# A change to a kernel

A Trainium2 kernel in raw Bass. Each change is traced through the code before it is run; then its result is given, and at the end why.

## The inputs

From the reference program:

~~~python
D_MODEL = 1024
BATCH = 1
SEQ = 512
DEPTH = 2
DEC_BATCH = 8
DEC_SEQ = 16
PAST_LEN = 1024
CHUNK = 64
HEAD_DIM = 64
H_RET = 6
H_SWA = 6
KV_SWA = 2
G_SWA = H_SWA // KV_SWA
H_CA = 4
MIX_WIDTH = (H_RET + H_SWA + H_CA) * HEAD_DIM
SWA_WINDOW = 128
SWA_PREV_CHUNKS = SWA_WINDOW // CHUNK
SWA_ROWS = SWA_PREV_CHUNKS * CHUNK
CA_PREV_CHUNKS = 8
CA_ROWS = CA_PREV_CHUNKS * CHUNK
REL_CLIP = 128
N_REL = 2 * REL_CLIP + 1
D_FF = 2816
CONV_W = 3
EPS = 1e-6
ROPE_BASE = 10000.0
NEG_INF = -1e30
SPLIT_HEADS = (H_RET, H_RET, H_RET, H_RET, H_SWA, KV_SWA, KV_SWA, H_CA, H_CA, H_CA)
SPLIT_SIZES = tuple(h * HEAD_DIM for h in SPLIT_HEADS)
IN_COLS = sum(SPLIT_SIZES)
kernel_name = "hybrid_streaming_encoder_step"
_drawn_inputs = setup_inputs
def setup_inputs(seed: int = 0) -> dict:
    key = jax.random.key(seed)
    ks = jax.random.split(key, 24)
    f32 = jnp.float32
    def nrm(k, shape, scale):
        return jax.random.normal(k, shape, f32) * scale
    swa_rows = min(SWA_ROWS, PAST_LEN)
    ca_rows = min(CA_ROWS, PAST_LEN)
    return {
        "x_prompt": nrm(ks[0], (BATCH, SEQ, D_MODEL), 1.0),
        "x_sample": nrm(ks[1], (DEC_BATCH, DEC_SEQ, D_MODEL), 1.0),
        "cache_swa_k": nrm(ks[2], (DEPTH, DEC_BATCH, swa_rows, KV_SWA, HEAD_DIM), 1.0),
        "cache_swa_v": nrm(ks[3], (DEPTH, DEC_BATCH, swa_rows, KV_SWA, HEAD_DIM), 1.0),
        "cache_ca_k": nrm(ks[4], (DEPTH, DEC_BATCH, ca_rows, H_CA, HEAD_DIM), 1.0),
        "cache_ca_v": nrm(ks[5], (DEPTH, DEC_BATCH, ca_rows, H_CA, HEAD_DIM), 1.0),
        "state_ret": nrm(ks[6], (DEPTH, DEC_BATCH, H_RET, HEAD_DIM, HEAD_DIM), 1.0),
        "state_ffn_conv": nrm(ks[7], (DEPTH, DEC_BATCH, CONV_W - 1, D_FF), 1.0),
        "w_in": nrm(ks[8], (DEPTH, D_MODEL, IN_COLS), D_MODEL ** -0.5),
        "w_out": nrm(ks[9], (DEPTH, MIX_WIDTH, D_MODEL), MIX_WIDTH ** -0.5),
        "attn_sinks": nrm(ks[10], (DEPTH, H_SWA), 0.5),
        "rel_bias_table": nrm(ks[11], (DEPTH, N_REL, H_CA), 0.1),
        "norm_mix": 1.0 + nrm(ks[12], (DEPTH, D_MODEL), 0.01),
        "norm_ffn": 1.0 + nrm(ks[13], (DEPTH, D_MODEL), 0.01),
        "w_gate": nrm(ks[14], (DEPTH, D_MODEL, D_FF), D_MODEL ** -0.5),
        "w_up": nrm(ks[15], (DEPTH, D_MODEL, D_FF), D_MODEL ** -0.5),
        "conv_w": nrm(ks[16], (DEPTH, CONV_W, D_FF), CONV_W ** -0.5),
        "conv_b": nrm(ks[17], (DEPTH, D_FF), 0.01),
        "w_down": nrm(ks[18], (DEPTH, D_FF, D_MODEL), D_FF ** -0.5),
        "norm_final": 1.0 + nrm(ks[19], (D_MODEL,), 0.01),
    }
def setup_inputs(seed=0):
    import zlib
    import numpy as np
    out = dict(_drawn_inputs(seed))
    spreads = {}
    factors = {'attn_sinks': 64.0,
     'rel_bias_table': 4.815,
     'norm_mix': 3.362,
     'norm_ffn': 4.892,
     'conv_b': 7.32,
     'norm_final': 32.353}
    for name, (base, spread) in spreads.items():
        noise = np.random.default_rng([zlib.crc32(name.encode()), seed]).standard_normal(out[name].shape)
        drawn = base * np.exp(spread * noise) if base else spread * noise
        out[name] = jnp.asarray(drawn.astype(out[name].dtype))
    for name, factor in factors.items():
        out[name] = (out[name] * factor).astype(out[name].dtype)
    return out
~~~

## The kernel

This version passes the check below. Parts that the changes do not touch are left out, as marked.

~~~python
import concourse.bass as bass
from concourse import mybir
from contextlib import ExitStack
F32 = mybir.dt.float32
F32R = mybir.dt.float32r
ALU = mybir.AluOpType
ACT = mybir.ActivationFunctionType
AX = mybir.AxisListType
DEPTH, D_MODEL, D_FF, HEAD_DIM = 2, 1024, 2816, 64
SEQ, STREAMS, STEP = 512, 8, 16
P = 128
PROMPT_BLOCKS = SEQ // P
BLOCKS = PROMPT_BLOCKS + 1
SAMPLE = PROMPT_BLOCKS
FRAMES = SEQ + STREAMS * STEP
HALF = FRAMES // 2
HALF_PROMPT, HALF_SAMPLE = SEQ // 2, STREAMS * STEP // 2
KT = D_MODEL // P
GRAIN = 64
H_RET, H_SWA, KV_SWA, G_SWA, H_CA = 6, 6, 2, 3, 4
SWA_CACHE, CA_CACHE = 128, 512
# ... lines 22 to 33 left out
GROUPS, FEATURES, FEATURE_UNIT = 4, 8, 16
# ... lines 35 to 44 left out
FFN_HALVES = 2
# ... lines 46 to 67 left out
class Signal:
    def __init__(self, sem, keys):
        self.sem, self.keys = sem, list(keys)
        self.place = {k: n + 1 for n, k in enumerate(self.keys)}
        self.sent = 0
    def done(self, instruction, key):
# ... lines 74 to 79 stand in the diff
          swa_kt, swa_v, ca_kt, ca_v, ret_state, conv_state, y_out, feat_out, tokv_out, ret_p_out, ret_s_out, conv_out,
          swa_kt_copy, swa_v_copy, ca_kt_copy, ca_v_copy):
    ctx = ExitStack()
    with ctx:
        def sb(name, shape, dt=F32, scope=ctx):
            return scope.enter_context(nc.sbuf_tensor(name, shape, dt))
        def sem(name):
            return ctx.enter_context(nc.semaphore(name))
        def signal(name, keys):
            return Signal(sem(name), keys)
        X = sb("X", [P, KT, FRAMES])
# ... lines 91 to 94 left out
        GAIN = sb("GAIN", [P, DEPTH, 2, KT])
        GAINF = sb("GAINF", [P, KT])
# ... lines 97 to 102 left out
        MEAN = sb("MEAN", [P, H_RET])
        ROOT = sb("ROOT", [GRAIN, 2, HALF // GRAIN])
        RSC = sb("RSC", [P, BLOCKS])
# ... lines 106 to 116 left out
        with ExitStack() as under:
            SQ = sb("SQ", [P, FRAMES], scope=under)
            ACC = sb("ACC", [P, FRAMES], scope=under)
# ... lines 120 to 122 left out
        RS = sb("RS", [P, FRAMES])
        with ExitStack() as ffn:
# ... lines 125 to 129 left out
            YT = sb("YT", [P, FRAMES], scope=ffn)
# ... lines 131 to 135 left out
        F = sb("F", [P, 8, FRAMES])
# ... lines 137 to 143 left out
        MS = sb("MS", [P, 5, P])
# ... lines 145 to 152 left out
        PSUM = ctx.enter_context(nc.psum_tensor("PSUM", [P, 8, 512], F32))
        def const(name):
            return CONST[:, _C[name][0]:_C[name][1]]
        IDENT, ONES = const("ident"), const("ones")
        WINDOW = const("window")
        raw_loaded = [sem(f"raw_loaded{s}") for s in range(2)]
        hi_ready = [sem(f"hi_ready{s}") for s in range(2)]
        lo_ready = [sem(f"lo_ready{s}") for s in range(2)]
        unit_used = [sem(f"unit_used{s}") for s in range(2)]
        const_loaded, once_loaded, gain_loaded = sem("const_loaded"), sem("once_loaded"), sem("gain_loaded")
        SP_X, ACT_X = (2, 3, 5, 7), (1, 4, 6)
        x_loaded = [sem(f"x_loaded{k}") for k in range(KT)]
        sinks_loaded = sem("sinks_loaded")
        ONCE = 16 * 2
        states_loaded, rel_loaded, rel_rows_loaded = sem("states_loaded"), sem("rel_loaded"), sem("rel_rows_loaded")
        swa_loaded, swa_values_loaded = sem("swa_loaded"), sem("swa_values_loaded")
        cak_loaded = [sem(f"cak_loaded{s}") for s in range(2)]
        cav_loaded = [sem(f"cav_loaded{s}") for s in range(2)]
        hist_loaded = sem("hist_loaded")
        copied, attention_stored, tails_stored, y_stored = (sem("copied"), sem("attention_stored"),
                                                            sem("tails_stored"), sem("y_stored"))
        STORES = 4
        state_stored = sem("state_stored")
# ... lines 176 to 181 stand in the diff
        normed_lo = signal("normed_lo", [(n, k) for n in NORMS for k in range(KT)])
        residual = sem("residual")
        RESIDUALS = KT * (1 + FFN_HALVES)
        grouped = signal("grouped", [(g, b) for g in range(GROUPS) for b in range(SAMPLE)])
        token_ready = signal("token_ready", [(g, b) for g in range(GROUPS) for b in range(BLOCKS)])
        in_copied = signal("in_copied", range(FEATURES))
# ... lines 188 to 269 left out
        def bank(key, width=512):
            return PSUM[:, (order[key] + FIRST_BANK) % 8, 0:width]
        sinks_negated = sem("sinks_negated")
# ... lines 273 to 291 left out
        pool_passed, sync_passed = sem("pool_passed"), sem("sync_passed")
        pads_zeroed, hist_placed = sem("pads_zeroed"), sem("hist_placed")
        gate_copied = sem("gate_copied")
        tails_kept = sem("tails_kept")
        tap_done, gelu_done, up_copied = sem("tap_done"), sem("gelu_done"), sem("up_copied")
        conv_step = sem("conv_step")
        product_done = sem("product_done")
        y_hi, y_lo = sem("y_hi"), sem("y_lo")
# ... lines 300 to 306 stand in the diff
        def unit_use(l, n, extra=0):
            return l * SLOT_USES + n // 2 + extra
        def product_wait(engine, l, n, extra=0):
            engine.wait_ge(unit_used[n % 2], CREDIT + unit_use(l, n, extra) + 1)
        def group_bank(g, b):
            return (GROUP_BANK[g] + b) % 8
        def group_wait(engine, l, g, b):
            if b < SAMPLE:
# ... lines 315 to 351 left out
        CA_WIDTH = CA_CACHE + STEP
# ... lines 353 to 361 left out
        def _(sp):
            def load_unit(l, n, source, extra=0, width=KT * P):
                s = n % 2
                sp.wait_ge(lo_ready[s], CREDIT + unit_use(l, n, extra))
                sp.dma_start(RAW[:, s, 0:width], source).then_inc(raw_loaded[s], 16)
            load_unit(0, 0, w_in[0, 0])
            for k in SP_X:
                sp.dma_start(X[:, k, :], x_in[:, k, :]).then_inc(x_loaded[k], 16)
            load_unit(0, 1, w_in[0, 1])
            for k in range(KT):
                sp.wait_ge(x_loaded[k], 16)
                nc.sync.sem_inc(residual, 1)
# ... lines 374 to 380 stand in the diff
                    load_unit(l, n, w_in[l, n, :, 0:unit_width(n)], width=unit_width(n))
                    if n == 10:
                        column_sums.wait(sp, l, "mix")
                        for b2 in range(2):
                            sp.dma_start(CAK[:, b2, :, :], ca_kt[l, b2]).then_inc(cak_loaded[b2], 16)
                    if n == 11:
                        for b2 in range(2):
                            sp.dma_start(CAV[:, b2, :, :], ca_v[l, b2]).then_inc(cav_loaded[b2], 16)
                rotary_step.wait(sp, l, (SAMPLE, 4))
                sp.dma_start(STAB[:, :], rel_rows[l]).then_inc(rel_rows_loaded, 16)
                ret_done.wait(sp, l, ("out", SAMPLE))
                sp.dma_start(TAB[:, :, :], rel[l]).then_inc(rel_loaded, 16)
                def load_keys(r):
                    att_done.wait(sp, l, ("cas scores", r - 1, 1))
                    for b2 in range(2):
                        sp.dma_start(CAK[:, b2, :, :], ca_kt[l, 2 * r + b2]).then_inc(cak_loaded[b2], 16)
                def load_values(r):
                    att_done.wait(sp, l, ("cas out", r - 1))
                    for b2 in range(2):
                        sp.dma_start(CAV[:, b2, :, :], ca_v[l, 2 * r + b2]).then_inc(cav_loaded[b2], 16)
                load_keys(1)
                load_keys(2)
                product_wait(sp, l, IN_UNITS - 1)
                sp.dma_start(SWK[:, :, :], swa_kt[l]).then_inc(swa_loaded, 16)
                load_values(1)
                load_keys(3)
                sp.dma_start(SWV[:, :, :], swa_v[l]).then_inc(swa_values_loaded, 16)
# ... lines 408 to 411 left out
                sp.wait_ge(attention_stored, 16 * STORES * (l + 1))
                sp.sem_inc(sync_passed, 1)
                sp.wait_ge(residual, l * RESIDUALS + KT + 1)
                sp.dma_start(HIST[:, :, :, :], conv_state[l]).then_inc(hist_loaded, 16)
                with sp.Fori(0, FFN_HALVES) as h:
                    with sp.Fori(0, FF_HALF) as f:
                        for j in range(2):
                            load_unit(l, FFN_UNIT + j, w_gu[l, h, f, j], extra=h * FFN_EXTRA + f)
                    with sp.Fori(0, KT) as m:
                        for j in range(2):
                            load_unit(l, DOWN_UNIT + j, w_down[l, h, m, j, :, 0:DOWN_SPLIT[j] * P],
# ... lines 423 to 436 stand in the diff
                    squares_step.done(nc.gpsimd.tensor_tensor((SQ if k else ACC)[:, :], X[:, k, :], X[:, k, :],
                                                              ALU.mult), (name, max(2 * k - 1, 0)))
                    if k:
                        squares_step.wait(pool, l, (name, 2 * k - 1))
                        squares_step.done(nc.gpsimd.tensor_tensor(ACC[:, :], ACC[:, :], SQ[:, :], ALU.add),
                                          (name, 2 * k))
            def rotate(l, b):
# ... lines 444 to 449 left out
                d0 = _C["decay"][0] + 12 * int(b == SAMPLE)
# ... lines 451 to 453 left out
                rotary_step.done(nc.gpsimd.tensor_tensor(a[:, :, 0:half], x[:, :, half:], table("sin", 0, half),
                                                         ALU.mult), (b, 0))
                rotary_step.done(nc.gpsimd.tensor_tensor(a[:, :, half:], x[:, :, 0:half], table("sin", half, half),
                                                         ALU.mult), (b, 1))
                rotary_step.wait(pool, l, (b, 1))
                rotary_step.done(nc.gpsimd.tensor_tensor(x, x, table("cos", 0, HEAD_DIM), ALU.mult), (b, 2))
                rotary_step.wait(pool, l, (b, 2))
                rotary_step.done(nc.gpsimd.tensor_tensor(x, x, a, ALU.add), (b, 3))
                rotary_step.wait(pool, l, (b, 3))
# ... lines 463 to 470 stand in the diff
                    rotate(l, b)
                zeroed.done(nc.gpsimd.memset(SPREAD[:, 0:H_RET * P], 0.0), "retention")
                ret_done.wait(pool, l, ("out", SAMPLE))
# ... lines 474 to 481 left out
                token_ready.wait(pool, l, (2, SAMPLE))
# ... lines 483 to 496 left out
                in_copied.wait(pool, l, FEATURES - 1)
                token_ready.wait(pool, l, (VALUES, SAMPLE))
                pool.dma_start(feat_out[l], F[:, :, :]).then_inc(attention_stored, 16)
# ... lines 500 to 510 left out
                def ffn_tile(t):
# ... lines 512 to 521 left out
                    nc.gpsimd.tensor_tensor(prompt_of(YT[:, :]), prompt_of(UT[:, :]),
                                            halves(CT[:, 0:SEQ]), ALU.mult).then_inc(product_done, 1)
                    ct_streams = bass.AP(tensor=CT[:, :].tensor, offset=CT[:, CONV_ROW:].offset,
                                         ap=[CT[:, :].ap[0], [4 * CONV_STREAM, 2], [CONV_STREAM, 4], [1, STEP]])
                    nc.gpsimd.tensor_tensor(
                        sample_of(YT[:, :]).rearrange("p a (b t) -> p a b t", t=STEP),
                        sample_of(UT[:, :]).rearrange("p a (b t) -> p a b t", t=STEP),
                        ct_streams, ALU.mult).then_inc(product_done, 1)
# ... lines 530 to 534 left out
                for out, src in ((swa_kt_copy, swa_kt), (swa_v_copy, swa_v)):
                    pool.dma_start(out[l], src[l]).then_inc(copied, 16)
                with pool.Fori(2 * STREAMS, FF_TILES) as t:
                    ffn_tile(t)
# ... lines 539 to 545 stand in the diff
        @block.scalar
        def _(act):
            def hi(l, n, extra=0, width=KT * P):
                s = n % 2
# ... lines 550 to 552 left out
                nc.scalar.activation(WH[:, s, 0:width], RAW[:, s, 0:width], ACT.Copy).then_inc(hi_ready[s], 1)
            def norm(l, name):
                column_sums.wait(act, l, name)
                if name == "mix":
                    nc.scalar.activation(RSC[:, :], PSUM[:, 7, 0:BLOCKS], ACT.Sqrt, bias=const("eps"),
                                         scale=1.0 / D_MODEL)
# ... lines 559 to 561 left out
            def norm_hi(l, name, which, first_residual, tiles=range(KT)):
                for k in tiles:
                    xh = norm_tile(name, k)[0]
                    act.wait_ge(residual, first_residual + k + 1 - KT)
                    normed_hi.done(nc.scalar.activation(xh, X[:, k, :], ACT.Copy,
                                                        scale=GAIN[:, bass.ds(l, 1), which, k:k + 1]
                                                        .rearrange("p a b -> p (a b)")), (name, k))
            def take_qk(l, b):
                turned.wait(act, l, b)
                cols = slice(P * b, P * b + P)
# ... lines 572 to 579 left out
            def take_group(l, g):
                for b in range(BLOCKS):
                    group_wait(act, l, g, b)
                    parts = ((0, 1, ACT.Copy), (1, 4, ACT.Silu)) if g == 2 else ((0, GROUP_WIDTH[g] // P, ACT.Copy),)
                    for first, end, function in parts:
                        last = nc.scalar.activation(T[:, b, 4 * g + first:4 * g + end, :],
                                                    PSUM[:, group_bank(g, b), P * first:P * end]
                                                    .rearrange("p (s n) -> p s n", n=P),
                                                    function, scale=RSC[:, b:b + 1])
# ... lines 589 to 632 left out
            def take_turns(l, u):
                kind, i = u
                for m, k in enumerate(turn_jobs(u)):
                    att_done.wait(act, l, k)
                    if kind == "swa":
                        count, _ = swa_keys(i)
# ... lines 639 to 647 left out
                        src, dst = bank(k, w), TURNED[:, i % 2, 512 * m:512 * m + w]
                    out_act.done(nc.scalar.activation(dst, src, ACT.Copy), k)
            act.dma_start(X[:, 0, :], x_in[:, 0, :]).then_inc(x_loaded[0], 16)
# ... lines 651 to 656 stand in the diff
            norm_hi(0, "mix", 0, KT, [1])
            hi(0, 1)
# ... lines 659 to 664 stand in the diff
            act.dma_start(GAINF[:, :], gain_final).then_inc(once_loaded, 16)
            act.dma_start(CONVP[:, :, :, :], conv_par).then_inc(once_loaded, 16)
# ... lines 667 to 672 stand in the diff
                        rstd_ready.wait(act, l, "mix columns")
                    for g in range(GROUPS):
                        if n == GROUP_UNIT[g] + KT // SLABS:
# ... lines 676 to 700 left out
                for b, a in MIX_JOBS:
                    att_done.wait(act, l, ("mix", b, a))
# ... lines 703 to 716 left out
                for h in range(FFN_HALVES):
                    with act.Fori(0, FF_HALF) as f:
# ... lines 719 to 726 left out
                        nc.scalar.activation(CT[:, :], GP[:, 2:], ACT.Copy, scale=par(2)).then_inc(tap_done, 1)
# ... lines 728 to 733 left out
                        nc.scalar.activation(YH[:, f, :], YT[:, :], ACT.Copy).then_inc(y_hi, 1)
                    following = h == FFN_HALVES - 1 and l < DEPTH - 1
                    for m in range(KT - 1):
                        for j in range(2):
                            hi(l, DOWN_UNIT + 2 + j, h * FFN_EXTRA + m, DOWN_SPLIT[j] * P)
                        if following:
                            norm_hi(l + 1, "mix", 0, (l + 1) * RESIDUALS + KT, [m])
                    if h < FFN_HALVES - 1:
                        for j in range(2):
                            hi(l, FFN_UNIT + j, FFN_EXTRA)
                    if following:
# ... lines 745 to 750 stand in the diff
                else:
                    act.wait_ge(half_added, DEPTH * FFN_HALVES)
                cols = slice(HALF * a, HALF * (a + 1))
                nc.scalar.activation(UT[:, cols], X[:, KT - 1, cols], ACT.Square).then_inc(last_square, 1)
            for a in range(2):
# ... lines 756 to 761 stand in the diff
                s = n % 2
                dve.wait_ge(hi_ready[s], unit_use(l, n, extra) + 1)
                nc.vector.tensor_tensor(WL[:, s, 0:width], RAW[:, s, 0:width], WH[:, s, 0:width].bitcast(F32),
                                        ALU.subtract).then_inc(lo_ready[s], 1)
            def reciprocal_root(l, name):
                root_ready.wait(dve, l, name)
                rstd_ready.done(nc.vector.reciprocal(RS[:, :], RS[:, :]), name)
            def norm_lo(l, name, which, first_residual, tiles=range(KT)):
                for k in tiles:
                    xh, xl = norm_tile(name, k)
                    dve.wait_ge(residual, first_residual + k + 1 - KT)
                    normed_hi.wait(dve, l, (name, k))
                    normed_lo.done(nc.vector.scalar_tensor_tensor(out=xl, in0=X[:, k, :],
# ... lines 775 to 798 left out
            def prompt_state(l, i):
                key = ("state", i)
                ret_done.wait(dve, l, key)
                for h2 in range(2):
                    rows, cols = slice(64 * h2, 64 * h2 + 64), slice(64 * h2, 64 * h2 + 64)
# ... lines 804 to 840 left out
            def spread_keys(l, h):
                if h == 3:
                    ret_done.wait(dve, l, ("out", SAMPLE))
# ... lines 844 to 861 left out
            def retention_variance(l):
                var = VAR[:, :, :].rearrange("p b h -> p (b h)")
                ret_stat.wait(dve, l, (SAMPLE, 4))
# ... lines 865 to 869 left out
            def retention_step(l, f):
# ... lines 871 to 882 left out
                if f == 5:
# ... lines 884 to 887 left out
                    in_copied.wait(dve, l, 1)
# ... lines 889 to 914 left out
            def place_swa_queries(l):
                zeroed.wait(dve, l, "swa queries")
                for g in range(G_SWA):
                    for kv in range(KV_SWA):
                        rows = slice(64 * kv, 64 * kv + 64)
                        c = (kv * G_SWA + g) * STEP
                        last = nc.vector.tensor_copy(QS[rows, :, c:c + STEP],
                                                     F[rows, SWA_Q + g, SEQ:].rearrange("p (b t) -> p b t", t=STEP))
                queries_spread.done(last, "swa")
            def take_scores(l, u):
                kind, i = u
                if kind == "swa":
                    count, w0 = swa_keys(i)
                    scores = PS[:, :].rearrange("p (h n) -> p h n", h=H_SWA)[:, :, w0:]
                    for k in score_jobs(u):
                        att_done.wait(dve, l, k)
                        _, _, kv, g = k
# ... lines 932 to 971 left out
                else:
                    p = sample_probs(i)
                    for a, k in enumerate(score_jobs(u)):
                        att_done.wait(dve, l, k)
                        cols = slice(CA_CACHE, CA_WIDTH) if a else slice(0, CA_CACHE)
# ... lines 977 to 1044 left out
            for l in range(DEPTH):
                for n in range(2, IN_UNITS):
                    lo(l, n, width=unit_width(n))
                    if n == 4:
                        root_ready.wait(dve, l, "mix")
# ... lines 1050 to 1052 left out
                    if n == 8:
                        states_zeroed.done(nc.vector.memset(SP[:, :, :, :], 0.0), "states")
                        rstd_ready.wait(dve, l, "mix")
                        states_zeroed.wait(dve, l, "states")
                    if n == 9 and l == 0:
                        dve.wait_ge(sinks_loaded, 32)
                        nc.vector.tensor_scalar(NSINK[:, :, :], SINK[:, :, :], -1.0, None, ALU.mult)\
                            .then_inc(sinks_negated, 1)
                        nc.vector.tensor_scalar(NSINKR[0:SWA_ROWS, :], SINKR[0:SWA_ROWS, :], -1.0, None, ALU.mult)\
                            .then_inc(sinks_negated, 1)
                        dve.wait_ge(sinks_negated, 2)
                    if 0 <= n - 1 - FEATURE_UNIT < FEATURES:
                        retention_step(l, n - 1 - FEATURE_UNIT)
# ... lines 1066 to 1073 stand in the diff
                    for v in ATT_UNITS[n + 3:n + 4]:
                        take_scores(l, v)
                    if n + 2 != SWA_SAMPLE:
# ... lines 1077 to 1082 stand in the diff
                    if n == CAS_BACK:
                        att_done.wait(dve, l, ("cas back",))
                        for h2 in range(2):
                            rows = slice(64 * h2, 64 * h2 + 64)
                            src = bank(("cas back",)).rearrange("p (b a h t) -> p h a b t", b=STREAMS, a=2, h=2)[rows, h2]
                            last = nc.vector.tensor_copy(MS[rows, 3:5, :].rearrange("p a (b t) -> p a b t", t=STEP), src)
                        take(l, ("cas back",), last)
                mixed_hi.wait(dve, l, "sample")
                mixed_sample_lo.done(nc.vector.tensor_tensor(mixed_cols(XNL, SAMPLE, 3, 5), MS[:, :, :],
                                                             mixed_cols(XNH, SAMPLE, 3, 5).bitcast(F32), ALU.subtract),
                                     "sample")
                for b, a in MIX_JOBS:
                    key, n = ("mix", b, a), 4 if b < SAMPLE else 3
# ... lines 1096 to 1099 left out
                for m in range(KT):
                    product_wait(dve, l, OUT_UNIT + m)
                    b = 2 * (m % 2)
                    nc.vector.tensor_tensor(halves(X[:, m, :]), PSUM[:, b:b + 2, 0:HALF], halves(X[:, m, :]), ALU.add)\
                        .then_inc(residual, 1)
# ... lines 1105 to 1113 left out
                for h in range(FFN_HALVES):
                    with dve.Fori(0, FF_HALF) as f:
# ... lines 1116 to 1125 left out
                        nc.vector.tensor_tensor(halves(GP[:, 2:CONV_ROW]), prompt_sums(0), prompt_of(RS[:, :]),
                                                ALU.mult).then_inc(gate_copied, 1)
                        nc.vector.tensor_tensor(streams[:, :, :, 2:], sample_sums(0)
                                                .rearrange("p a (b t) -> p a b t", t=STEP),
                                                sample_of(RS[:, :]).rearrange("p a (b t) -> p a b t", t=STEP),
                                                ALU.mult).then_inc(gate_copied, 1)
                        dve.wait_ge(tap_done, n + 1)
                        nc.vector.scalar_tensor_tensor(out=CT[:, :], in0=GP[:, 1:1 + CONV_OUT], scalar=par(1),
                                                       in1=CT[:, :], op0=ALU.mult, op1=ALU.add).then_inc(conv_step, 1)
                        dve.wait_ge(conv_step, CREDIT + 2 * n + 1)
                        nc.vector.scalar_tensor_tensor(out=CT[:, :], in0=GP[:, 0:CONV_OUT], scalar=par(0),
                                                       in1=CT[:, :], op0=ALU.mult, op1=ALU.add).then_inc(conv_step, 1)
# ... lines 1138 to 1145 left out
                    def add_down(m, parity):
# ... lines 1147 to 1149 left out
                        nc.vector.tensor_tensor(x, PSUM[:, b:b + 2, 0:HALF], x, ALU.add).then_inc(residual, 1)
# ... lines 1151 to 1164 left out
                    for a in range(2):
                        cols = slice(HALF * a, HALF * (a + 1))
                        if a:
                            product_wait(dve, l, DOWN_UNIT + 1, h * FFN_EXTRA + KT - 1)
                        nc.vector.tensor_tensor(X[:, KT - 1, cols], PSUM[:, 6 + a, 0:HALF], X[:, KT - 1, cols], ALU.add)\
                            .then_inc(residual if a else half_added, 1)
                    if h < FFN_HALVES - 1:
                        lo(l, FFN_UNIT + 1, FFN_EXTRA)
                    if following:
                        lo(l + 1, 1)
                        norm_lo(l + 1, "mix", 0, (l + 1) * RESIDUALS + KT, [KT - 1])
            diagonals = [RS[0:GRAIN, HALF * a:HALF * (a + 1)].rearrange("p (j n) -> p j n", n=GRAIN) for a in range(2)]
            shape = [GRAIN, HALF // GRAIN, GRAIN]
            for a in range(2):
# ... lines 1179 to 1181 left out
                nc.vector.tensor_tensor(diagonals[a], IDENT[0:GRAIN, 0:GRAIN].rearrange("p (o n) -> p o n", o=1)
                                        .to_broadcast(shape), spread(ROOT[:, a, :], shape), ALU.mult)\
                    .then_inc(final_diagonal, 1)
# ... lines 1185 to 1191 stand in the diff
        @block.tensor
        def _(pe):
            def product_by_half(l, n, parts, b, extra, tiles, first, half_done):
                s = n % 2
                pe.wait_ge(lo_ready[s], CREDIT + unit_use(l, n, extra) + 1)
                for a in range(2):
                    for k in range(tiles):
                        xh, xl = parts(first + k)
                        for w, x in ((WH, xh), (WH, xl), (WL, xh)):
                            last = nc.tensor.matmul(PSUM[:, b + a, 0:HALF], w[:, s, P * k:P * (k + 1)],
                                                    x[:, HALF * a:HALF * (a + 1)], start=False,
                                                    stop=k == tiles - 1 and w is WL)
# ... lines 1204 to 1225 left out
            def sum_columns(l, name):
                pe.wait_ge(const_loaded, 16)
                squares_step.wait(pe, l, (name, 2 * KT - 2))
                first = {"mix": 5, "ffn": 4}[name]
                if name == "mix":
                    for b in range(BLOCKS):
                        nc.tensor.matmul(PSUM[:, 7, b:b + 1], block_cols(ACC[:, :], b), ONES[:, 0:1],
                                         start=True, stop=True)
                for a in range(2):
                    last = nc.tensor.matmul(PSUM[:, first + a, 0:HALF], ONES, ACC[:, HALF * a:HALF * (a + 1)],
                                            start=True, stop=True)
# ... lines 1237 to 1243 stand in the diff
                    if b >= 3:
                        token_ready.wait(pe, l, (0, b - 3))
                elif g == 2:
# ... lines 1247 to 1285 left out
            def retention_scores(l, b):
                cols = slice(P * b, P * b + P)
# ... lines 1288 to 1307 left out
            def retention_out(l, b):
                sample = b == SAMPLE
                cols = slice(P * b, P * b + P)
# ... lines 1311 to 1316 left out
                else:
                    token_ready.wait(pe, l, (VALUES, SAMPLE))
# ... lines 1319 to 1335 left out
            def retention_sample_state(l, a):
# ... lines 1337 to 1339 left out
                else:
                    in_copied.wait(pe, l, FEATURES - 2)
# ... lines 1342 to 1349 left out
            def retention_step(l, f):
# ... lines 1351 to 1360 left out
                if f == 6:
                    ret_act.wait(pe, l, ("out", SAMPLE))
# ... lines 1363 to 1367 left out
            def scores(l, u):
                kind, i = u
                if kind == "swa":
                    count, w0 = swa_keys(i)
                    for g, n in ((0, 2), (2, 1)):
                        keys = [("swa scores", i, kv, g) for kv in range(KV_SWA)]
# ... lines 1374 to 1442 left out
            def outs(l, u):
                kind, i = u
                for a, key in enumerate(out_jobs(u)):
# ... lines 1446 to 1471 left out
                    else:
                        for b2 in range(2):
                            pe.wait_ge(cav_loaded[b2], 16 * (4 * l + i + 1))
                        for tb in range(5):
                            for b2 in range(2):
                                for pair in range(2):
                                    r0 = 32 * (2 * b2 + pair)
                                    c = P * tb + r0
                                    v = (CAV[:, b2, tb, P * pair:P * (pair + 1)] if tb < 4
                                         else T[:, SAMPLE, CA_V + pair, :])
                                    last = mm(bank(key, P)[r0:r0 + 32], TURNED[:, i % 2, c:c + 32], v, start=tb == 0, stop=tb == 4)
# ... lines 1483 to 1488 stand in the diff
                        token_products(l, g, kk, (lambda k: normed_lo.wait(pe, l, ("mix", k))) if g == 0 else None,
                                       sums=g == 0 and kk == 3)
                turn(l, 0)
                token_ready.wait(pe, l, (VALUES, 2))
                for f in range(FEATURES):
                    for e in range(f):
                        if FEATURE_BANK[e] == FEATURE_BANK[f] and FEATURE_BANK[f] not in FEATURE_BANK[e + 1:f]:
                            in_copied.wait(pe, l, e)
                    if FEATURE_BANK[f] == 6:
                        qk_ready.wait(pe, l, SAMPLE)
# ... lines 1499 to 1502 left out
                in_copied.wait(pe, l, FEATURES - 1)
# ... lines 1504 to 1528 left out
                def mixed_ready(k):
                    if k % 4 == 0:
                        out_dve.wait(pe, l, ("mix", SAMPLE, 0) if k == 0 else ("mix", SAMPLE - 1, 1))
                for m in range(KT):
                    if m >= 2:
                        pe.wait_ge(residual, l * RESIDUALS + KT + m - 1)
# ... lines 1535 to 1541 left out
                pe.wait_ge(residual, l * RESIDUALS + 2 * KT - 1)
                gate(0, 0, ready=lambda k: normed_lo.wait(pe, l, ("ffn", k)))
                sum_columns(l, "ffn")
                up(0, 0)
                for h in range(FFN_HALVES):
# ... lines 1547 to 1549 left out
                    with pe.Fori(0, KT // 2) as m2:
                        pe.wait_ge(y_lo, CREDIT + l * FF_TILES + h * FF_HALF + DOWN_SPLIT[0])
                        for j in range(2):
                            extra = h * FFN_EXTRA + 2 * m2 + j
                            b = 4 + 2 * j
                            pe.wait_ge(residual, l * RESIDUALS + KT + KT + KT * h + 2 * m2 + j - 1)
# ... lines 1556 to 1563 left out
            squares_step.wait(pe, DEPTH, ("mix", 2 * KT - 4))
            for a in range(2):
                pe.wait_ge(last_square, a + 1)
                for j in range(HALF // GRAIN):
                    c = HALF * a + GRAIN * j
                    nc.tensor.matmul(PSUM[0:GRAIN, a, j:j + 1], ACC[:, c:c + GRAIN], ONES[:, 0:1], start=True, stop=False)
                    last = nc.tensor.matmul(PSUM[0:GRAIN, a, j:j + 1], UT[:, c:c + GRAIN], ONES[:, 0:1],
                                            start=False, stop=True)
# ... lines 1572 to 1579 stand in the diff
    c = np.zeros((P, N_CONST), f32)
    p = np.arange(P)
    def put(name, value):
        c[:, _C[name][0]:_C[name][1]] = np.asarray(value, f32).reshape(P, -1)
# ... lines 1584 to 1608 left out
def kernel(x_prompt, x_sample, cache_swa_k, cache_swa_v, cache_ca_k, cache_ca_v, state_ret, state_ffn_conv, w_in,
# ... lines 1610 to 1613 left out
    L, S = DEPTH, STREAMS
# ... lines 1615 to 1617 left out
    def tiles(w, n):
# ... lines 1619 to 1709 left out
~~~

## The check

Each version is built for the chip and then run in the instruction-level simulator with its race detector on. The run must end, and the outputs must be finite and agree with the reference within bounds. A version can fail by a data race, a semaphore race, a deadlock, NaN or inf, wrong values, a read of memory that it has not written, or a refusal by the build. The simulator fills memory that was never written with NaN and refuses most reads of bytes that still belong to an earlier tile.

## Change 1, to the kernel above

~~~diff
--- before.py
+++ after.py
@@ -74,6 +74,10 @@
         assert self.keys[self.sent % len(self.keys)] == key, (self.keys[self.sent % len(self.keys)], key)
         self.sent += 1
         return instruction.then_inc(self.sem, 1)
+    def reach(self, instruction, key):
+        steps = self.place[key] - self.sent % len(self.keys)
+        self.sent += steps
+        return instruction.then_inc(self.sem, steps)
     def wait(self, engine, layer, key):
         engine.wait_ge(self.sem, layer * len(self.keys) + self.place[key])
 def build(nc, x_in, consts, w_in, w_out, w_gu, w_down, gains, gain_final, conv_par, sinks, sinks_rows, rel, rel_rows,
@@ -176,6 +180,7 @@
         NORMS = ("mix", "ffn")
         squares_step = signal("squares_step", [(n, k) for n in NORMS for k in range(2 * KT - 1)])
         column_sums = signal("column_sums", NORMS)
+        head_zeros, head_square, head_added = sem("head_zeros"), sem("head_square"), sem("head_added")
         root_ready = signal("root_ready", NORMS)
         rstd_ready = signal("rstd_ready", ("mix columns", "mix", "ffn"))
         normed_hi = signal("normed_hi", [(n, k) for n in NORMS for k in range(KT)])
@@ -300,7 +305,9 @@
         half_product, half_added = sem("half_product"), sem("half_added")
         last_square, final_sums, final_root = sem("last_square"), sem("final_sums"), sem("final_root")
         final_inverse, final_diagonal, final_rstd = sem("final_inverse"), sem("final_diagonal"), sem("final_rstd")
-        final_ready = sem("final_ready")
+        final_ready, final_copied, final_shared = sem("final_ready"), sem("final_copied"), sem("final_shared")
+        final_twin = sem("final_twin")
+        DVE_TILES, POOL_TILES = (0, 1, 2, 3, 7), (4, 5, 6)
         block = ctx.enter_context(nc.Block())
         def halves(ap):
             return ap.rearrange("p (a n) -> p a n", a=2)
@@ -374,7 +381,8 @@
             for l in range(DEPTH):
                 for n in range(2 if l else 0):
                     load_unit(l, n, w_in[l, n])
-                squares_step.wait(sp, l, ("mix", 0))
+                if l:
+                    squares_step.wait(sp, l, ("mix", 0))
                 sp.wait_ge(residual, l * RESIDUALS + KT)
                 sp.dma_start(ST[:, :, :, :], ret_state[l]).then_inc(states_loaded, 16)
                 for n in range(2, IN_UNITS):
@@ -423,14 +431,14 @@
                                       extra=h * FFN_EXTRA + m, width=DOWN_SPLIT[j] * P)
             for a in range(2):
                 cols = slice(HALF * a, HALF * (a + 1))
-                for k in range(0, KT, 2):
-                    sp.wait_ge(final_ready, KT * a + k + 2)
-                    sp.dma_start(y_out[:, k:k + 2, cols], X[:, k:k + 2, cols]).then_inc(y_stored, 16)
-            sp.wait_ge(y_stored, 16 * KT)
+                for k, n in ((0, 2), (2, 2), (7, 1)):
+                    sp.wait_ge(final_ready, len(DVE_TILES) * a + min(k + n, len(DVE_TILES)))
+                    sp.dma_start(y_out[:, k:k + n, cols], X[:, k:k + n, cols]).then_inc(y_stored, 16)
+            sp.wait_ge(y_stored, 16 * 8)
         @block.gpsimd
         def _(pool):
-            def squares(l, name, first_residual, tiles=KT):
-                for k in range(tiles):
+            def squares(l, name, first_residual, tiles=range(KT)):
+                for k in tiles:
                     pool.wait_ge(residual, first_residual + k + 1 - KT)
                     if k >= 1:
                         squares_step.wait(pool, l, (name, 2 * k - 2))
@@ -463,8 +471,18 @@
                 rotary_step.done(nc.gpsimd.tensor_tensor(x, x, decay, ALU.mult), (b, 4))
             for s in (tails_kept, product_done):
                 nc.gpsimd.sem_inc(s, CREDIT)
+            nc.gpsimd.memset(MS[:, :, :], 0.0).then_inc(head_zeros, 1)
+            normed_lo.wait(pool, 0, ("mix", KT - 1))
+            for k in range(1, KT - 1):
+                pool.wait_ge(head_square, k + 1)
+                if k > 1:
+                    pool.wait_ge(head_added, k - 1)
+                last = nc.gpsimd.tensor_tensor(ACC[:, :], F[:, 0, :] if k == 1 else ACC[:, :], F[:, k, :], ALU.add)
+                if k < KT - 2:
+                    last.then_inc(head_added, 1)
+            squares_step.reach(last, ("mix", 2 * KT - 4))
             with pool.Fori(0, DEPTH) as l:
-                squares(l, "mix", l * RESIDUALS + KT)
+                squares(l, "mix", l * RESIDUALS + KT, [KT - 1])
                 pool.wait_ge(const_loaded, 16)
                 for b in range(BLOCKS):
                     token_ready.wait(pool, l, (1, b))
@@ -539,7 +557,12 @@
                 pool.wait_ge(tails_kept, CREDIT + 2 * FF_TILES * (l + 1))
                 pool.dma_start(conv_out[l], TAIL[:, :, :]).then_inc(tails_stored, 16)
                 pool.wait_ge(tails_stored, 16 * (l + 1))
-            squares(DEPTH, "mix", DEPTH * RESIDUALS + KT, tiles=KT - 1)
+                squares(l + 1, "mix", (l + 1) * RESIDUALS + KT, range(KT - 1))
+            for a in range(2):
+                cols = slice(HALF * a, HALF * (a + 1))
+                pool.wait_ge(final_copied, len(POOL_TILES) + a + 1)
+                for k in POOL_TILES:
+                    nc.gpsimd.tensor_tensor(X[:, k, cols], X[:, k, cols], YT[:, cols], ALU.mult).then_inc(final_shared, 1)
             pool.wait_ge(copied, 16 * (2 * STREAMS + 2) * DEPTH)
             pool.wait_ge(attention_stored, 16 * STORES * DEPTH)
             pool.wait_ge(state_stored, 16 * DEPTH)
@@ -651,6 +674,11 @@
             act.dma_start(GAIN[:, :, :, :], gains).then_inc(gain_loaded, 16)
             for k in ACT_X:
                 act.dma_start(X[:, k, :], x_in[:, k, :]).then_inc(x_loaded[k], 16)
+            act.wait_ge(head_zeros, 1)
+            nc.scalar.activation(MEAN[:, 0:1], MS[:, 0, 0:1], ACT.Copy)
+            def head_squares(tiles):
+                for k in tiles:
+                    nc.scalar.activation(F[:, k, :], X[:, k, :], ACT.Square).then_inc(head_square, 1)
             act.wait_ge(gain_loaded, 16)
             norm_hi(0, "mix", 0, KT, [0])
             hi(0, 0)
@@ -659,6 +687,7 @@
             norm_hi(0, "mix", 0, KT, range(2, 4))
             act.dma_start(CONST[:, :], consts).then_inc(const_loaded, 16)
             norm_hi(0, "mix", 0, KT, range(4, KT))
+            head_squares(range(3))
             act.dma_start(SINK[:, :, :], bass.AP(tensor=sinks.tensor, offset=sinks.offset,
                                                  ap=[[0, P], [1, DEPTH * H_SWA]])).then_inc(sinks_loaded, 16)
             act.dma_start(SINKR[0:SWA_ROWS, :], sinks_rows).then_inc(sinks_loaded, 16)
@@ -667,6 +696,8 @@
             for l in range(DEPTH):
                 for n in range(2, IN_UNITS):
                     hi(l, n, width=unit_width(n))
+                    if l == 0 and n in (2, 3):
+                        head_squares(range(2 * n - 1, 2 * n + 1))
                     if n == 4:
                         act.wait_ge(const_loaded, 16)
                         norm(l, "mix")
@@ -745,6 +776,10 @@
                         for n in range(2):
                             hi(l + 1, n)
                         norm_hi(l + 1, "mix", 0, (l + 1) * RESIDUALS + KT, [KT - 1])
+            nc.scalar.activation(RSC[:, 0:1], ONES[:, 0:1], ACT.Sqrt)
+            for k in POOL_TILES:
+                squares_step.wait(act, DEPTH, ("mix", 2 * k))
+                nc.scalar.activation(X[:, k, :], X[:, k, :], ACT.Copy, scale=GAINF[:, k:k + 1]).then_inc(final_copied, 1)
             for a in range(2):
                 if a:
                     act.wait_ge(residual, DEPTH * RESIDUALS + KT)
@@ -756,6 +791,13 @@
                 act.wait_ge(final_sums, a + 1)
                 nc.scalar.activation(ROOT[:, a, :], PSUM[0:GRAIN, a, 0:HALF // GRAIN], ACT.Sqrt,
                                      bias=const("eps")[0:GRAIN], scale=1.0 / D_MODEL).then_inc(final_root, 1)
+            for a in range(2):
+                act.wait_ge(final_twin, a + 1)
+                nc.scalar.activation(YT[:, HALF * a:HALF * (a + 1)], PSUM[:, 4 + a, 0:HALF], ACT.Copy).then_inc(final_copied, 1)
+            for a in range(2):
+                cols = slice(HALF * a, HALF * (a + 1))
+                act.wait_ge(final_shared, len(POOL_TILES) * (a + 1))
+                act.dma_start(y_out[:, 4:7, cols], X[:, 4:7, cols]).then_inc(y_stored, 16)
         @block.vector
         def _(dve):
             def lo(l, n, extra=0, width=KT * P):
@@ -1066,8 +1108,6 @@
                 retention_step(l, FEATURES - 1)
                 take_scores(l, ATT_UNITS[2])
                 finish_retention(l)
-                in_copied.wait(dve, l, FEATURES - 2)
-                place_swa_queries(l)
                 for n, u in enumerate(ATT_UNITS):
                     if n + 2 == SWA_SAMPLE:
                         finish_probs(l, ATT_UNITS[n + 2])
@@ -1077,6 +1117,9 @@
                         for v in ATT_UNITS[n + 2:n + 3]:
                             finish_probs(l, v)
                     take_out(l, u)
+                    if n == 1:
+                        in_copied.wait(dve, l, FEATURES - 2)
+                        place_swa_queries(l)
                     if n == OUT_WEIGHTS:
                         for m in range(2):
                             lo(l, OUT_UNIT + m)
@@ -1185,7 +1228,7 @@
             for a in range(2):
                 cols = slice(HALF * a, HALF * (a + 1))
                 dve.wait_ge(final_rstd, a + 1)
-                for k in range(KT):
+                for k in DVE_TILES:
                     nc.vector.scalar_tensor_tensor(out=X[:, k, cols], in0=X[:, k, cols], scalar=GAINF[:, k:k + 1],
                                                    in1=PSUM[:, 2 + a, 0:HALF], op0=ALU.mult, op1=ALU.mult)\
                         .then_inc(final_ready, 1)
@@ -1237,7 +1280,8 @@
                 column_sums.done(last, name)
             def group_bank_free(l, g, b):
                 if g == 0:
-                    pe.wait_ge(residual, l * RESIDUALS + KT - 1)
+                    if b == SAMPLE:
+                        pe.wait_ge(residual, l * RESIDUALS + KT - 1)
                 elif g == 1:
                     if b == 0:
                         root_ready.wait(pe, l, "mix")
@@ -1483,6 +1527,9 @@
                     att_done.done(last, key)
             for s in unit_used:
                 nc.tensor.sem_inc(s, CREDIT)
+            pe.wait_ge(head_zeros, 1)
+            for _ in range(6):
+                nc.tensor.matmul(PSUM[:, 6, :], MS[:, 0, :], MS[:, 0:4, :].rearrange("p a n -> p (a n)"), start=True, stop=True)
             with pe.Fori(0, DEPTH) as l:
                 for g in range(GROUPS):
                     for kk in range(KT // SLABS):
@@ -1572,8 +1619,9 @@
                 last.then_inc(final_sums, 1)
             for a in range(2):
                 pe.wait_ge(final_diagonal, a + 1)
-                nc.tensor.matmul(PSUM[:, 2 + a, 0:HALF], ONES[0:GRAIN, :], RS[0:GRAIN, HALF * a:HALF * (a + 1)],
-                                 start=True, stop=True).then_inc(final_rstd, 1)
+                for b, done in ((2, final_rstd), (4, final_twin)):
+                    nc.tensor.matmul(PSUM[:, b + a, 0:HALF], ONES[0:GRAIN, :], RS[0:GRAIN, HALF * a:HALF * (a + 1)],
+                                     start=True, stop=True).then_inc(done, 1)
 def _constants():
     import numpy as np
     f32 = np.float32
~~~

### Trace

1. Hunks in order.
- `Signal.reach`: one increment of several steps.
- New semaphores `head_zeros`, `head_square`, `head_added`, `final_copied`, `final_shared`, `final_twin`; `DVE_TILES` (0,1,2,3,7), `POOL_TILES` (4,5,6).
- SP: the `squares_step ("mix", 0)` wait before the ST load is dropped for layer 0; stores become tiles 0-1, 2-3 and 7 per half.
- Pool: memset of MS; layer-0 adds of F[:, 0..6] into ACC; `squares` split into tile 7 at the loop head and tiles 0..6 at the loop end; final multiply of X[4..6] by YT.
- ACT: dummy write to MEAN; squares of X into F; dummy Sqrt into RSC[:, 0:1]; X[4..6] scaled by GAINF in place; PSUM banks 4, 5 copied to YT; stores of X[4:7].
- DVE: `place_swa_queries` moved to n == 1; final scaling over `DVE_TILES`.
- PE: the residual wait in `group_bank_free` kept only for b == SAMPLE; six warm-up matmuls into bank 6; twin matmuls into banks 4, 5.

2. `squares_step` counting. There are 30 keys, 15 per norm. `reach(last, ("mix", 12))` has place 13 and sent 0, so it adds 13. Tile 7 then emits keys 13 and 14, giving 15. The "ffn" keys bring 30. At the loop end tiles 0..6 emit keys 0..12, giving 43 after layer 0 and 73 after layer 1. The builder asserts see keys in order: 13, 14, ffn 0..14, then 30 % 30 = 0. Tile 7 of layer 1 waits for 30 + 13 = 43, which layer 0's end reaches. PE's final wait for (DEPTH, ("mix", 12)) is 73. The counts agree.

3. Head sums. ACT emits squares 0-2, then `range(3, 5)` at n = 2 and `range(5, 7)` at n = 3, so `head_square` reaches 7. Pool at k = 1 waits 2, at k = 6 waits 7. `head_added` is raised for k = 1..5, and k = 6 waits 5. Each add is chained to the previous one. X[:, k] for ACT's squares is covered by its `residual` waits in `norm_hi`, up to 8. Is the memset of MS complete before its readers? Both ACT and PE wait `head_zeros >= 1`. Later writes of F wait on PE feature products, which follow `sum_columns`, which waits for key ("mix", 14), after Pool's reads of F. ACC and SQ are in the scope `under`, so later buffers may share their bytes. The new adds come after `normed_lo ("mix", 7)`; which buffers alias them is in left-out lines.

4. Dropped SP wait for layer 0. ST is loaded after `residual >= 8`. In layer 0 no earlier reader of ST is printed, and SQ is first written at tile 7. ST's placement is left out, so nothing printed shows a conflict.

5. SP stores. For a = 0 the thresholds are min(2,5) = 2, min(4,5) = 4, min(8,5) = 5. For a = 1 they are 7, 9, 10. DVE order 0,1,2,3,7 matches these: tile 7 is the fifth increment. Six SP stores and two ACT stores give 8 × 16 = 128, equal to `16 * 8`.

6. In-place scaling of X[4..6] on ACT. For k = 4 the wait is 60 + 9 = 69, the add that follows Pool's square of X[4]; k = 6 waits 73. Pool's square waited `residual >= 48 + 8 + k + 1 - 8`, so DVE's last add to X[k] is also covered. `norm_hi` is not called after the last layer. GAINF was loaded with `once_loaded`, issued from ACT's own queue. Issue is not completion, and any ACT wait on `once_loaded` would sit in left-out lines; CONVP shares that semaphore and ACT reads `par(2)` in the FFN, so such a wait is needed there already. This cannot be closed further from the print.

7. `final_copied` is raised 1..3 by the scalings and 4, 5 by the YT copies. Pool waits 4 for a = 0 and 5 for a = 1, which covers both inputs. `final_shared` reaches 3 and 6, matching ACT's store waits. Is the old content of YT free? Its last readers are ACT's YH copy and the lo split, which PE awaited through `y_lo` before the down products that precede the final matmuls. YT is declared in the closed `ffn` scope, but the layer code already uses it by the same handle; YT[:, half] is written by ACT before Pool reads it. The result is X·gain·PSUM, the same product as on DVE.

8. Banks 4, 5. The twin matmuls follow `final_diagonal`, raised by DVE after its residual adds. The last DVE read of bank 4/5 is `add_down` for m = 6, and the `residual` count that covers it was awaited by Pool, then `squares_step` 73 by PE. DVE reads banks 2, 3 while ACT reads 4, 5, so the banks differ. Pool touches no PSUM.

9. Bank 6 warm-up. Output is [128, 512] fp32, one bank, with start and stop on each. The later writes to bank 6 are from PE, and the Trainium skill, PSUM — Partial Sum Buffer, states that matmuls start and complete in program order.

10. `group_bank_free` for g == 0. In layer 1, banks for b < 4 are now written with no residual wait. The down products use banks 4-5 and 6-7 only, and the first token products wait `normed_lo ("mix", k)` on DVE. GROUP_BANK is left out. If group 0 starts at bank 0, the sample block lands in bank 4, the one the kept wait protects, which fits the edit.

11. Dummy MEAN write. `nc.scalar.activation(MEAN[:, 0:1], ...)` carries no increment. Later ACT instructions increment `normed_hi`, on which DVE waits, so a later DVE write of MEAN is behind it on ACT's FIFO queue.

12. Dummy RSC write. The last writer of RSC is DVE's reciprocal in layer 1 ("mix columns"), awaited by ACT at `rstd_ready.wait(act, l, "mix columns")`. Readers are ACT's `take_group` calls long before, with awaited increments between. ONES was loaded under `const_loaded`, awaited by ACT at n == 4. Nobody reads RSC afterwards.

13. `squares` at the loop end in layer 0 writes ACC and SQ for layer 1. It comes after the `tails_stored` wait and after the residual counts 25..31, so PE's "ffn" column sums are long finished. The program position equals the old loop head, so the ordering is unchanged for l = 1 and for the final call.

14. `place_swa_queries` moves into iteration n == 1, after `take_scores(ATT_UNITS[4])`. A deadlock would need a unit up to index 4 to depend on `queries_spread`. ATT_UNITS and SWA_SAMPLE are left out, so this is not decidable here.

15. Weighing. No printed line shows a fault; counts, banks and read-after-write chains close. The open points are the alias layout of ACC, ST and F, GROUP_BANK, and ATT_UNITS order. The riskiest new access is Pool's in-place multiply of X[4..6] by YT, closed by `pool.wait_ge(final_copied, len(POOL_TILES) + a + 1)`. A data race in unseen aliasing ranks as the possible alternative; the forecast is a pass.

Verdict before the run: it passes the check (chance of passing: 62 in 100).

### Result

The version passed the check. It also gave the right result on a Trainium2 chip.

## Why change 1 passed

A near version failed with a data race:

~~~text
PsumBankConflict: PSUM bank conflict (core 0): Activation READ(PSUM) and the earlier DVE READ(PSUM) both use PSUM bank 2, partitions 0-31, and nothing orders them: the earlier instruction is DVE instruction #1001 and engine Activation is only synchronized with DVE instructions through #994.
[cut]
~~~

From that version to this one:

~~~diff
--- before.py
+++ after.py
@@ -307,4 +307,5 @@
         final_inverse, final_diagonal, final_rstd = sem("final_inverse"), sem("final_diagonal"), sem("final_rstd")
         final_ready, final_copied, final_shared = sem("final_ready"), sem("final_copied"), sem("final_shared")
+        final_twin = sem("final_twin")
         DVE_TILES, POOL_TILES = (0, 1, 2, 3, 7), (4, 5, 6)
         block = ctx.enter_context(nc.Block())
@@ -792,6 +793,6 @@
                                      bias=const("eps")[0:GRAIN], scale=1.0 / D_MODEL).then_inc(final_root, 1)
             for a in range(2):
-                act.wait_ge(final_rstd, a + 1)
-                nc.scalar.activation(YT[:, HALF * a:HALF * (a + 1)], PSUM[:, 2 + a, 0:HALF], ACT.Copy).then_inc(final_copied, 1)
+                act.wait_ge(final_twin, a + 1)
+                nc.scalar.activation(YT[:, HALF * a:HALF * (a + 1)], PSUM[:, 4 + a, 0:HALF], ACT.Copy).then_inc(final_copied, 1)
             for a in range(2):
                 cols = slice(HALF * a, HALF * (a + 1))
@@ -1619,6 +1620,7 @@
             for a in range(2):
                 pe.wait_ge(final_diagonal, a + 1)
-                nc.tensor.matmul(PSUM[:, 2 + a, 0:HALF], ONES[0:GRAIN, :], RS[0:GRAIN, HALF * a:HALF * (a + 1)],
-                                 start=True, stop=True).then_inc(final_rstd, 1)
+                for b, done in ((2, final_rstd), (4, final_twin)):
+                    nc.tensor.matmul(PSUM[:, b + a, 0:HALF], ONES[0:GRAIN, :], RS[0:GRAIN, HALF * a:HALF * (a + 1)],
+                                     start=True, stop=True).then_inc(done, 1)
 def _constants():
     import numpy as np
~~~

The change has two engines read the final reciprocal root out of PSUM at the same time. DVE scales `DVE_TILES` with `in1=PSUM[:, 2 + a, 0:HALF]` after `dve.wait_ge(final_rstd, a + 1)`, and ACT copies the same values into YT for Pool. No semaphore orders these two readers against each other. What keeps it right is `for b, done in ((2, final_rstd), (4, final_twin)):`, which writes a second copy into banks 4 and 5, with ACT reading `PSUM[:, 4 + a, 0:HALF]` after `act.wait_ge(final_twin, a + 1)`.

In the near version ACT read `PSUM[:, 2 + a, 0:HALF]` after the same `final_rstd` wait as DVE. Both were ordered behind PE but not behind each other. The message names an Activation read and an earlier DVE read of bank 2, partitions 0-31, with Activation synchronized only through #994 and the DVE read at #1001. That read is likely one of the final `scalar_tensor_tensor` instructions for a = 0.

The rule comes from the Trainium skill, PSUM — Partial Sum Buffer: two engines on one bank and quadrant at once raise a collision error, reads against reads included, and colliding readers mostly get wrong data. The message agrees. The near version on a chip: not run. Before the change DVE alone read banks 2 and 3 in the final scaling.

The trace in hindsight. The forecast was right. Step 8 decided it: DVE reads banks 2, 3 while ACT reads 4, 5. Step 15 named Pool's multiply as the riskiest access; the near run points to ACT's PSUM copy instead. Steps 3, 4, 6, 10 and 14 rested on left-out lines: the buffers under ACC and SQ, the placement of ST, an ACT wait on `once_loaded`, GROUP_BANK (a guess that group 0 starts at bank 0) and the order of ATT_UNITS. Steps 7 and 12 did so too: the lo split that reads YT and DVE's reciprocal into RSC are not printed. The pass settles these for the checker: no race, no deadlock, right values. The chip run gave the right result as well.

To carry over. When a change splits the evacuation of one PSUM result between ACT and DVE, check that the two engines read different banks or quadrants, or are ordered against each other; a shared wait on the producing matmul orders neither reader behind the other.
